# A change to a kernel

A Trainium2 kernel in raw Bass. Each change is traced through the code before it is run; then its result is given, and at the end why.

## The inputs

From the reference program:

~~~python
D_MODEL = 1024
BATCH = 1
SEQ = 512
DEPTH = 2
HEAD_DIM = 64
FOX_HEADS = 6
DIFF_HEADS = 4
DIFF_QK_DIM = 32
DIFF_V_DIM = 64
DSA_HEADS = 6
DSA_KV_DIM = 64
IDX_HEADS = 4
IDX_DIM = 64
DSA_TOPK = 256
ROPE_THETA = 500000.0
ROPE_FRACTION = 4
Q_BLOCK = 128
NORM_EPS = 1e-6
FFN_HIDDEN = -(-8 * D_MODEL // (3 * 256)) * 256
MIX_WIDTH = FOX_HEADS * HEAD_DIM + DIFF_HEADS * DIFF_V_DIM + DSA_HEADS * HEAD_DIM
SPLIT_SIZES = (
    FOX_HEADS * HEAD_DIM,
    FOX_HEADS * HEAD_DIM,
    FOX_HEADS * HEAD_DIM,
    FOX_HEADS,
    DIFF_HEADS * 2 * DIFF_QK_DIM,
    DIFF_HEADS * 2 * DIFF_QK_DIM,
    DIFF_HEADS * DIFF_V_DIM,
    DSA_HEADS * HEAD_DIM,
    DSA_KV_DIM,
    DSA_KV_DIM,
    IDX_HEADS * IDX_DIM,
    IDX_DIM,
    IDX_HEADS,
)
IN_WIDTH = sum(SPLIT_SIZES)
DEPTH_2 = 1
CHUNK = 64
LEFT_CHUNKS = 8
BAND = LEFT_CHUNKS + 1
ATTN_HEADS = 8
D_ATTN = ATTN_HEADS * HEAD_DIM
MAX_REL = 256
REL_FUTURE = CHUNK - 1
N_REL = REL_FUTURE + MAX_REL + 1
N_BRANCH = 2
def setup_inputs(seed=0):
    out = dict(first_inputs(seed))
    for name, value in second_inputs(seed + 1).items():
        if name != "x":
            out[name + "_2"] = value
    return out
def setup_inputs(seed=0):
    import zlib
    import numpy as np
    out = dict(_drawn_inputs(seed))
    spreads = {}
    factors = {'fox_qn': 5.565,
     'fox_kn': 5.888,
     'diff_qn': 3.655,
     'diff_kn': 3.068,
     'diff_subln': 3.412,
     'dsa_qn': 8.0,
     'dsa_kn': 5.714,
     'mix_norm_gain_2': 3.372,
     'b_gate_2': 5.967,
     'q_gain_2': 8.0,
     'k_gain_2': 8.0,
     'rel_bias_2': 3.531,
     'ssm_lambda_re_2': 64.0,
     'ssm_lambda_im_2': 3.157,
     'ssm_b_re_2': 3.153,
     'ssm_b_im_2': 3.804,
     'ssm_c_re_2': 3.437,
     'ssm_c_im_2': 3.564,
     'b_glu_2': 26.963,
     'group_bias_2': 35.522,
     'expert_bias_2': 36.451,
     'ffn_norm_gain_2': 5.537}
    for name, (base, spread) in spreads.items():
        noise = np.random.default_rng([zlib.crc32(name.encode()), seed]).standard_normal(out[name].shape)
        drawn = base * np.exp(spread * noise) if base else spread * noise
        out[name] = __import__('jax').numpy.asarray(drawn.astype(out[name].dtype))
    for name, factor in factors.items():
        out[name] = (out[name] * factor).astype(out[name].dtype)
    return out
~~~

## The kernel

This version passes the check below. Parts that the changes do not touch are left out, as marked.

~~~python
import math
from contextlib import ExitStack
import concourse.bass as bass
from concourse import mybir
F32 = mybir.dt.float32
F32R = mybir.dt.float32r
ALU = mybir.AluOpType
ACT = mybir.ActivationFunctionType
AX = mybir.AxisListType.X
P = 128
SEQ = 512
TB = SEQ // P
D = 1024
KD = D // P
DEPTH = 2
NORM_EPS = 1e-6
NEG = -1e30
TAKEN = -3e38
TAKEN_EDGE = -2e38
HEAD = 64
FOX = 6
DIFF = 4
DIFF_D = 32
DSA = 6
IDX = 4
# ... lines 26 to 38 left out
GROUPS, GROUP, STATE = 32, 16, 64
ST = GROUPS * STATE // P
SQT = SSM // P
PER = ST // SQT
MOE_G, MOE_E = 4, 4
EXPERTS = MOE_G * MOE_E
ROUTES = MOE_G + EXPERTS
CHOSEN = 2
# ... lines 47 to 49 left out
C_ID, C_TRI, C_ONE, C_CHUNK, C_CAUSAL = 0, P, 2 * P, 3 * P, 4 * P
C_ROPE = C_CAUSAL + SEQ
# ... lines 52 to 64 left out
    def __init__(self, nc, ctx):
        self.nc, self.ctx = nc, ctx
    def sb(self, name, shape, dt=F32, ctx=None):
        return (ctx or self.ctx).enter_context(self.nc.sbuf_tensor(name + self.tag, shape, dt))
    def psum(self, name, shape, ctx):
        return ctx.enter_context(self.nc.psum_tensor(name + self.tag, shape, F32))
    def sem(self, name, ctx):
        s = ctx.enter_context(self.nc.semaphore(name + self.tag))
        self.to_clear.append(s)
        return s
    def used_sems(self):
        old, self.to_clear = self.to_clear, []
# ... lines 77 to 83 left out
def chained(engine, sem):
    count = [0]
    def link(ins):
        count[0] += 1
        ins.then_inc(sem, 1)
        engine.wait_ge(sem, count[0])
    return link
# ... lines 91 to 106 left out
def transpose_split(core, name, src, hi, lo, tiles, gain=None, gain_dram=None, norm=False, ahead=None, rows=None):
# ... lines 108 to 110 left out
        gain_row = None
# ... lines 112 to 118 left out
        banks = [core.psum(f"{name}_ps{b}", [P, SEQ], st) for b in range(4)]
# ... lines 120 to 123 left out
        scaled = core.sem(f"{name}_scaled", st)
        turned = core.sem(f"{name}_turned", st)
        hi_done = core.sem(f"{name}_hi_done", st)
        lo_done = core.sem(f"{name}_lo_done", st)
# ... lines 128 to 191 left out
                def turn(k, t):
                    last = nc.tensor.transpose(banks[k % 4][:, t * P:(t + 1) * P], xs[:, t, k * P:(k + 1) * P], ident)
                    if t == TB - 1:
                        last.then_inc(turned, 1)
# ... lines 196 to 206 left out
    def __init__(self, core, name, chunk_dram, ctx):
        self.core, self.dram = core, chunk_dram
        self.loaded = [core.sem(f"{name}_chunk_in{c}", ctx) for c in range(2)]
        self.hi_done = core.sem(f"{name}_chunk_hi", ctx)
        self.lo_done = core.sem(f"{name}_chunk_lo", ctx)
# ... lines 212 to 220 left out
class NextNorm:
    def __init__(self, core, name, slots, gain_row, banks, ctx):
        self.core, self.slots, self.gain_row, self.banks = core, slots, gain_row, banks
        self.gain_in, self.squared, self.rooted, self.scaled, self.turned, self.hi_done, self.lo_done = (
            core.sem(f"{name}_{n}", ctx) for n in ("gain_in", "squared", "rooted", "scaled", "turned", "hi_done", "lo_done"))
    def load_gain(self, sp, gain_dram):
        sp.dma_start(self.gain_row, gain_dram).then_inc(self.gain_in, 16)
    def half(self, t, h):
        bank = self.banks[2 * (t % 2) + h][:].rearrange("p (k n) -> p k n", n=P)
        cut = (slice(None), slice(4 * h, 4 * h + 4), slice(t * P, (t + 1) * P))
        return bank, self.core.h_hi[cut], self.core.h_lo[cut]
    def square(self, act, t):
        if t >= 2:
            act.wait_ge(self.turned, 2 * (t - 1))
        self.core.nc.scalar.activation(self.slots[t % 2], self.core.x[:, t, :], ACT.Square,
                                       accum_out=self.core.norm_ss[:, t:t + 1]).then_inc(self.squared, 1)
    def root(self, pool, t):
        s_t = self.core.norm_ss[:, t:t + 1]
        pool.wait_ge(self.squared, t + 1)
        self.core.nc.gpsimd.tensor_scalar(s_t, s_t, 1.0 / D, NORM_EPS, ALU.mult, ALU.add).then_inc(self.rooted, 1)
        pool.wait_ge(self.rooted, 2 * t + 1)
        self.core.nc.gpsimd.tensor_tensor(self.core.norm_rstd[:, t:t + 1], s_t, self.core.norm_half[:, t:t + 1],
                                          ALU.pow).then_inc(self.rooted, 1)
    def scale(self, dve, t):
        if t == 0:
            dve.wait_ge(self.gain_in, 16)
        dve.wait_ge(self.rooted, 2 * t + 2)
        self.core.nc.vector.scalar_tensor_tensor(self.slots[t % 2], self.core.x[:, t, :], self.core.norm_rstd[:, t:t + 1],
                                                 self.gain_row, ALU.mult, ALU.mult).then_inc(self.scaled, 1)
    def turn(self, pe, t):
        pe.wait_ge(self.scaled, t + 1)
        if t >= 2:
            pe.wait_ge(self.lo_done, 2 * (t - 1))
        for h in range(2):
            for k in range(4):
                col = (4 * h + k) * P
                last = self.core.nc.tensor.transpose(self.banks[2 * (t % 2) + h][:, k * P:(k + 1) * P],
                                                     self.slots[t % 2][:, col:col + P], self.core.const[:, C_ID:C_ID + P])
            last.then_inc(self.turned, 1)
    def hi(self, act, t):
        for h in range(2):
            bank, hi, _ = self.half(t, h)
            act.wait_ge(self.turned, 2 * t + h + 1)
            self.core.nc.scalar.copy(hi, bank).then_inc(self.hi_done, 1)
    def lo(self, dve, t):
        for h in range(2):
# ... lines 267 to 272 stand in the diff
    old = core.used_sems()
    with ExitStack() as st:
        gu_hi, gu_lo = ([[part[1], part[0]], [core.sb(f"{name}_gu_{p}{m}", [P, KD * HID], F32R, ctx=st) for m in range(2)]]
                        for p, part in (("hi", core.w_hi), ("lo", core.w_lo)))
        raw_gu = core.raw[1], core.raw[0]
        raw_d = core.sb(f"{name}_raw_d", [P, HB, D], ctx=st)
        gain_row = core.sb(f"{name}_gain_row", [P, D], ctx=st)
# ... lines 280 to 287 left out
        hi_done = core.sem(f"{name}_w_hi_done", st)
        lo_done = core.sem(f"{name}_w_lo_done", st)
# ... lines 290 to 295 left out
        added = core.sem(f"{name}_added", st)
        NT = TB * (D // 512)
        norm = NextNorm(core, f"{name}_norm", [raw_d[:, n, :] for n in range(2)], gain_row[:],
                        [up_ps[m][b] for b in range(HB) for m in range(2)], st)
# ... lines 300 to 456 left out
def bcast(ap, shape):
    return ap.broadcast_to(shape)
# ... lines 459 to 473 left out
NORMED = (1, 2, 3, 4, 6, 7, 9, 10)
# ... lines 475 to 494 left out
def mixer(core, w, layer):
    nc = core.nc
    par, const, x = core.par, core.const, core.x
    h_hi, h_lo, w_hi, w_lo, w_raw = core.h_hi, core.h_lo, core.w_hi, core.w_lo, core.raw
    old = core.used_sems()
    HK = KD // 2
    HALF = MIX_WIDTH * KD // 2
    BLK = range(1, TB)
    with ExitStack() as st:
# ... lines 504 to 512 left out
        root = [core.sb(f"mix_root{p}", [P, TB * 8], ctx=st) for p in range(len(NORMED))]
        half = core.sb("mix_half", [P, TB * 16], ctx=st)
        rope_a = core.sb("rope_a", [P, 2 * TB * (IDX + 1) * ROPE64], ctx=st)
# ... lines 516 to 518 left out
        best = core.sb("topk_best", [P, TB, 8], ctx=st)
        prob = [core.sb(f"prob{i}", [P, (i + 1) * P], ctx=st) for i in range(TB)]
        prob_t = [core.sb(f"prob_t{s}", [P, SEQ], ctx=st) for s in range(2)]
        neg_max = core.sb("neg_max", [P, TB], ctx=st)
# ... lines 523 to 529 stand in the diff
        sub = [core.sb(f"subln_ss{m}", [P, TB * 2], ctx=st) for m in range(2)]
        s_ps = [core.psum(f"s_ps{b}", [P, SEQ], st) for b in range(3)]
        t_ps = [core.psum(f"t_ps{b}", [P, SEQ], st) for b in range(2)]
        o_ps = core.psum("o_ps", [P, TB * HEAD], st)
        fill = [core.psum(f"fill_ps{b}", [P, SEQ], st) for b in range(2)]
# ... lines 535 to 542 left out
        top = {i: work[:, offs[i]:offs[i] + (i + 1) * P] for i in BLK}
        ident = const[:, C_ID:C_ID + P]
        rope = const[:, C_ROPE:C_ROPE + TB * ROPE_COLS].rearrange("p (t c) -> p t c", t=TB)
        def sem(name):
            return core.sem(f"mix_{name}", st)
        par_in, w_loaded = sem("par_in"), [sem("w_in0"), sem("w_in1")]
        norm = NextNorm(core, "n2", [sqk[:].rearrange("p t d -> p (t d)")[:, n * D:(n + 1) * D] for n in range(2)],
                        fqk[:].rearrange("p t h d -> p (t h d)")[:, 0:D], [s_ps[0], s_ps[1], s_ps[2], t_ps[0]], st)
        hi_done, lo_done = sem("w_hi_done"), sem("w_lo_done")
        summed, evicted = sem("summed"), sem("evicted")
# ... lines 553 to 558 left out
        scored, maxed, exped, turned = sem("scored"), sem("maxed"), sem("exped"), sem("turned")
        pt_dve, pt_act, valued, stored, inverted = (sem(n) for n in ("pt_dve", "pt_act", "valued", "stored", "inverted"))
        dotted, lam_exped, mixed, sub_squared, sub_meaned, sub_rooted, sub_done = (
            sem(n) for n in ("dotted", "lam_exped", "mixed", "sub_squared", "sub_meaned", "sub_rooted", "sub_done"))
        ot_turned, ot_hi, ot_lo = sem("ot_turned"), sem("ot_hi"), sem("ot_lo")
        out_summed, added, chain = sem("out_summed"), sem("added"), sem("chain")
# ... lines 565 to 572 left out
        def bank(kind, i):
# ... lines 574 to 593 left out
        with nc.Block() as block:
# ... lines 595 to 704 left out
                def square(p):
                    v, heads, d = group(p)
                    act.wait_ge(evicted, TB * (NORMED[p] + 1))
                    if p:
                        act.wait_ge(sq_summed, p)
                    sq = squares[:, 0:TB * heads * d].rearrange("p (t h d) -> p t h d", t=TB, d=d)
                    nc.scalar.activation(sq, v, ACT.Square).then_inc(squared, 1)
# ... lines 712 to 810 left out
            def _(dve):
# ... lines 812 to 831 left out
                def normalise(p):
# ... lines 833 to 836 left out
                    if NORMED[p] >= 6:
# ... lines 838 to 841 left out
                        for h0, count, name in parts:
                            turn = v[:, :, h0:h0 + count, 0:d // 4]
# ... lines 844 to 870 left out
                def score_max(n):
# ... lines 872 to 875 left out
                    bias = top[i] if a >= DSA0 and i else const[:, C_ROPE - (i + 1) * P:C_ROPE]
# ... lines 877 to 881 left out
                def copy_pt(n):
# ... lines 883 to 886 left out
                    nc.vector.tensor_copy(prob_t[n % 2][:, 0:width], t_ps[n % 2][:, 0:width]).then_inc(pt_dve, 1)
                def store(a):
                    dve.wait_ge(valued, TB * (a + 1))
                    nc.vector.reciprocal(inv_sum[:], row_sum[a % 2][:]).then_inc(inverted, 1)
# ... lines 891 to 897 left out
                    nc.vector.tensor_tensor(dst, o_ps[:].rearrange("p (t d) -> p t d", t=TB),
                                            bcast(inv_sum[:].unsqueeze(2), [P, TB, HEAD]), ALU.mult).then_inc(stored, 1)
                dve.wait_ge(par_in, 48)
# ... lines 901 to 907 stand in the diff
                s0 = PAR["diff_subln"]
                link(nc.vector.tensor_scalar(sub_gain[:], par[:, s0:s0 + HEAD], core.lam_init[:, 1:2], None, ALU.mult))
                dve.wait_ge(evicted, 2 * TB)
                fb = par[:, PAR["fox_fb"]:PAR["fox_fb"] + FOX].unsqueeze(1)
                nc.vector.tensor_tensor(z[:], idx[:, :, IDX_W + IDX:IDX_ALL], bcast(fb, [P, TB, FOX]), ALU.add).then_inc(zed, 1)
# ... lines 913 to 916 left out
                nc.vector.scalar_tensor_tensor(lf[:], z[:], 0.0, e[:], ALU.min, ALU.subtract).then_inc(lf_done, 1)
# ... lines 918 to 1102 left out
                def out(m):
                    g, t, c = m // 8, m % 8 // 2, m % 2
                    s = (MIX_IN + g) % 2
                    b = claim("out", m)
                    if m % 8 == 0:
                        pe.wait_ge(ot_lo, 2 * g + 2)
                        pe.wait_ge(lo_done, split(MIX_IN + g, 1))
                    w_k = [ww[s][:].rearrange("p (k n) -> p k n", k=2) for ww in (w_hi, w_lo)]
                    for k in range(2):
                        for n, (aw, ww) in enumerate(((o_hi, w_k[0]), (o_lo, w_k[0]), (o_hi, w_k[1]))):
                            last = nc.tensor.matmul(b[:], aw[:, 2 * g + k, t * P:(t + 1) * P], ww[:, k, c * 512:(c + 1) * 512],
                                                    start=k == 0 and n == 0, stop=k == 1 and n == 2)
                    last.then_inc(out_summed, 1)
# ... lines 1116 to 1171 left out
G_BIAS, PAR2_COLS = 0, ROUTES
F_GATE, F_GLU, F_D, FEATURE_COLS = 0, 2 * D // P, 2 * D // P + SQT, 2 * D // P + 2 * SQT
# ... lines 1174 to 1187 left out
POWERS = CH + 1
# ... lines 1189 to 1197 left out
def second_mixer(core, w):
    nc = core.nc
    const, par2, feature2 = core.const, core.par2, core.feature2
    h_hi, h_lo, w_hi, w_lo, w_raw = core.h_hi, core.h_lo, core.w_hi, core.w_lo, core.raw
    old = core.used_sems()
    HALF = W2_COLS * KD // 2
    with ExitStack() as st:
# ... lines 1205 to 1207 left out
        root = [core.sb(f"root2_{p}", [P, TB * 4], ctx=st) for p in range(4)]
# ... lines 1209 to 1224 left out
        gate1a = core.sb("gate1a", [P, 4 * SEQ], ctx=st)
# ... lines 1226 to 1228 left out
        rel_bias = core.sb("rel_bias", [P, 4 * SEQ], ctx=st)
        glu_in = core.sb("glu_in", [P, SQT, SEQ], ctx=st)
        units23 = core.sb("units23", [P, 4 * SEQ], F32R, ctx=st)
        s_lo = core.sb("s_lo", [P, SQT, SEQ], F32R, ctx=st)
        banks = [core.psum(f"bank2_{b}", [P, SEQ], st) for b in range(8)]
        fill, s_ps, t_ps, o_ps = banks[0:2], banks[2:5], banks[5:7], banks[7]
# ... lines 1235 to 1248 left out
        wide = spare_x(0, 2304).rearrange("p (i d c) -> p i d c", i=ST, d=POWERS)
# ... lines 1250 to 1254 left out
        bias = [rel_bias[:, SEQ * s:SEQ * (s + 1)] for s in range(2)]
# ... lines 1256 to 1259 left out
        prob = [probs[:, P * (i * (i + 1) // 2):P * ((i + 1) * (i + 2) // 2)] for i in range(TB)]
# ... lines 1261 to 1276 left out
        def sem(name):
            return core.sem(f"two_{name}", st)
# ... lines 1279 to 1282 left out
        hi_done, lo_done, summed = sem("w_hi_done"), sem("w_lo_done"), sem("summed")
        u_out, qkv_out, gate_out, glu_out, a_gated, s_gated, added = (
            sem(n) for n in ("u_out", "qkv_out", "gate_out", "glu_out", "a_gated", "s_gated", "added"))
        mults, exped0, halved, sined, scaled, diag_set, b_out, v_made, in_made, chain = (
            sem(n) for n in ("step_mult", "rate_exped", "angle", "sined", "b_scaled", "diag_set", "b_out", "out_made", "in_made", "chain"))
# ... lines 1288 to 1294 left out
        bias_done, scored, maxed, exped, turned = (sem(n) for n in ("bias_done", "scored", "maxed", "exped", "turned"))
        pt_dve, pt_act, valued, inverted, stored = (sem(n) for n in ("pt_dve", "pt_act", "valued", "inverted", "stored"))
        z_hi, z_lo, glued, zg, s_hi_done, s_lo_done = (sem(n) for n in ("z_hi", "z_lo", "glued", "zg", "s_hi_done", "s_lo_done"))
# ... lines 1298 to 1303 stand in the diff
            order += [("unit", REL_UNIT_AT[n])] if n in REL_UNIT_AT else []
# ... lines 1305 to 1310 left out
        def bank(kind, i):
# ... lines 1312 to 1333 left out
        with nc.Block() as block:
            @block.sync
            def _(sp):
                def load(c):
                    if c >= 3:
                        sp.wait_ge(lo_done, split(c - 2, 1))
                    sp.dma_start(w_raw[c % 2][:], w["w_two"][c]).then_inc(w_loaded[c % 2], 16)
                sp.dma_start(lam[:], w["lambda2"]).then_inc(rates_in, 16)
                for n in range(2):
                    sp.dma_start(step[n * STATE:(n + 1) * STATE, :],
                                 w["log_step2"][n].partition_broadcast(STATE)).then_inc(rates_in, 16)
# ... lines 1345 to 1351 left out
                def zero_rows(first, last):
# ... lines 1353 to 1358 stand in the diff
                save_u(0)
# ... lines 1360 to 1374 left out
                for i in range(CH):
                    rows = slice(i * GROUP, (i + 1) * GROUP)
# ... lines 1377 to 1381 left out
                for j in range(HEADS2):
# ... lines 1383 to 1385 left out
                    if j == 1:
# ... lines 1387 to 1392 left out
                        sp.dma_start(glu_in[:], core.y_save.rearrange("(f p) n -> p f n", p=P)).then_inc(y_back, 16)
# ... lines 1394 to 1398 left out
                sp.wait_ge(x_out, 16)
# ... lines 1400 to 1407 stand in the diff
                    s = c % 2
                    cols = slice(h * HALF, (h + 1) * HALF)
                    pool.wait_ge(hi_done, split(c, h))
                    nc.gpsimd.tensor_tensor(w_lo[s][:, cols], w_raw[s][:, cols], w_hi[s][:, cols].bitcast(F32),
                                            ALU.subtract).then_inc(lo_done, 1)
                def norm_root(p):
                    pool.wait_ge(sq_summed, p + 1)
                    nc.gpsimd.tensor_scalar(root[p][:], root[p][:], 1.0 / HEAD, NORM_EPS, ALU.mult, ALU.add).then_inc(rooted, 1)
                    pool.wait_ge(rooted, 2 * p + 1)
                    nc.gpsimd.tensor_tensor(root[p][:], root[p][:], half[:], ALU.pow).then_inc(rooted, 1)
# ... lines 1418 to 1478 left out
                            split_lo(21 + f // 4, h)
# ... lines 1480 to 1485 stand in the diff
                    s = c % 2
                    cols = slice(h * HALF, (h + 1) * HALF)
                    if h == 0:
                        if c >= 2:
                            act.wait_ge(w_loaded[s], 16 * (c // 2))
                            act.wait_ge(summed, sums[last_of(c - 2)])
                    nc.scalar.copy(w_hi[s][:, cols], w_raw[s][:, cols]).then_inc(hi_done, 1)
                def evict_u(f):
                    act.wait_ge(summed, sums["u", f])
                    nc.scalar.copy(u_t[:, f, :].rearrange("p (i n) -> p i n", i=CH),
                                   bank("u", f)[:].rearrange("p (n i) -> p i n", i=CH)).then_inc(u_out, 1)
# ... lines 1497 to 1503 left out
                def evict_gate(f):
# ... lines 1505 to 1510 left out
                    nc.scalar.activation(gate(f), bank("gate", f)[:], ACT.Identity,
                                         bias=feature2[:, F_GATE + f:F_GATE + f + 1]).then_inc(gate_out, 1)
                def square(p):
                    act.wait_ge(qkv_out, TB * (p + 1))
                    if p:
                        act.wait_ge(sq_summed, p)
                    nc.scalar.activation(squares[:].rearrange("p (t d) -> p t d", t=TB), heads_of(p), ACT.Square).then_inc(squared, 1)
# ... lines 1518 to 1520 left out
                def evict_unit(u):
# ... lines 1522 to 1527 left out
                    nc.scalar.activation(unit_in[u % 2], bank("unit", u)[:], ACT.Copy,
                                         scale=gain_t[:, u % 2:u % 2 + 1]).then_inc(unit_out, 1)
                def exp(n):
# ... lines 1531 to 1536 left out
                    nc.scalar.activation(prob[i], s_ps[n % 3][:, 0:(i + 1) * P], ACT.Exp, bias=neg_max[:, i:i + 1],
                                         scale=-1.0, accum_out=row_sum[a % 2][:, i:i + 1]).then_inc(exped, 1)
# ... lines 1539 to 1614 left out
                for n in range(REL_LAST + 1):
# ... lines 1616 to 1631 left out
                    if n in REL_GLU:
                        f = REL_GLU[n]
                        act.wait_ge(summed, sums["glu", f])
                        nc.scalar.activation(glu_in[:, f, :], bank("glu", f)[:], ACT.Identity,
                                             bias=feature2[:, F_GLU + f:F_GLU + f + 1]).then_inc(glu_out, 1)
# ... lines 1637 to 1661 left out
                for f in range(KD):
                    act.wait_ge(merged, f + 1)
                    nc.scalar.copy(m_hi[:, f, :], gate(f)).then_inc(m_hi_done, 1)
                    if f in (3, 7):
                        for h in range(2):
                            split_hi(21 + f // 4, h)
# ... lines 1668 to 1673 stand in the diff
                def tt(out, a, b, op):
                    link(nc.vector.tensor_tensor(out, a, b, op))
# ... lines 1676 to 1885 left out
                for f in range(KD):
# ... lines 1887 to 1889 left out
                    if f >= SQT:
# ... lines 1891 to 1893 left out
                        nc.vector.tensor_tensor(s_lo[:, k, :].rearrange(by_token, i=CH), z[:, k, :].rearrange(by_phase, i=CH),
                                                s_hi[:, k, :].bitcast(F32).rearrange(by_token, i=CH), ALU.subtract).then_inc(s_lo_done, 1)
                for f in range(KD):
                    dve.wait_ge(gate_done, KD + f + 1)
                    dve.wait_ge(summed, sums["brs", f])
                    nc.vector.tensor_tensor(gate(8 + f), bank("brs", f)[:], gate(8 + f), ALU.mult).then_inc(s_gated, 1)
                    if f >= 2:
                        dve.wait_ge(m_hi_done, f - 1)
                        nc.vector.tensor_tensor(m_lo[:, f - 2, :], gate(f - 2), m_hi[:, f - 2, :].bitcast(F32), ALU.subtract).then_inc(m_lo_done, 1)
                for f in (KD - 2, KD - 1):
                    dve.wait_ge(m_hi_done, f + 1)
                    nc.vector.tensor_tensor(m_lo[:, f, :], gate(f), m_hi[:, f, :].bitcast(F32), ALU.subtract).then_inc(m_lo_done, 1)
                dve.wait_ge(x_back, 16 * 2 * TB)
                for n in range(4 * TB):
                    c, t = divmod(n, TB)
# ... lines 1909 to 1914 stand in the diff
                    n = place[kind, i]
                    if n >= 2:
                        pe.wait_ge(*emptied_by(*order[n - 2]))
                    return bank(kind, i)
                def three(b, aw, ww, start, stop, swap=False):
                    for n, (x, y) in enumerate(((0, 0), (1, 0), (0, 1))):
                        lhs, rhs = (ww[y], aw[x]) if swap else (aw[x], ww[y])
# ... lines 1922 to 1925 left out
                def features(kind, f, c, col, acts, kd, k0, k1):
# ... lines 1927 to 1930 left out
                    ww = w_of(c, kd)
# ... lines 1932 to 1936 left out
                def tokens(kind, n, c, t, acts):
                    b = claim(kind, n)
                    pe.wait_ge(lo_done, split(c, 1))
                    ww = w_of(c, KD)
# ... lines 1941 to 2087 left out
                    features("brs", f, W2_S[f // 4], (f % 4) * P, (s_hi, s_lo), SQT, 0, SQT)
# ... lines 2089 to 2094 stand in the diff
        self.gu = [core.sb(f"moe_raw_gu{s}", [P, KD, 2 * HID], ctx=ctx) for s in range(2)]
        self.down = [core.sb(f"moe_raw_d{s}", [P, HB, D], ctx=ctx) for s in range(2)]
        self.gu_in = [[core.sem(f"moe_gu_in{s}{h}", ctx) for h in range(2)] for s in range(2)]
        self.down_in = [core.sem(f"moe_d_in{s}", ctx) for s in range(2)]
# ... lines 2099 to 2105 left out
    def ahead(self, sp):
        for s in range(2):
# ... lines 2108 to 2123 stand in the diff
        extra = core.sb("route_extra", [P, 3, EXPERTS], ctx=st)
# ... lines 2125 to 2170 stand in the diff
                for t in range(TB):
                    for b in range(t + 1):
                        m = C_TRI if b == t else C_ONE
                        last = nc.tensor.matmul(before_ps[:, t * EXPERTS:(t + 1) * EXPERTS], const[:, m:m + P],
                                                mask[:, 2, b, :], start=b == 0, stop=b == t)
# ... lines 2176 to 2185 stand in the diff
                nc.scalar.activation(prob, prob, ACT.Exp).then_inc(exped, 1)
            @block.vector
            def _(dve):
                link = chained(dve, chain)
                def tt(o, a, b, op):
# ... lines 2191 to 2235 stand in the diff
                for n in range(2, TB):
                    link(nc.vector.scalar_tensor_tensor(more, count_ps[:], 1.0 * n * P, more, ALU.is_gt, ALU.add))
                link(nc.vector.tensor_tensor_scan(upto, const[:, C_ONE:C_ONE + EXPERTS], more, 0.0, ALU.mult, ALU.add))
                tt(spill, upto, more, ALU.subtract)
                link(nc.vector.scalar_tensor_tensor(spill, spill, 1.0 * P, const[:, C_SPILL:C_SPILL + EXPERTS], ALU.mult, ALU.add))
# ... lines 2241 to 2248 left out
                link(nc.vector.tensor_reduce(slot_f[:], mask[:, 0:CHOSEN], AX, ALU.add))
                link(nc.vector.tensor_copy(slot[:], slot_f[:]))
                shape = [1, SPILLS, EXPERTS]
# ... lines 2252 to 2258 stand in the diff
        gu_hi = [core.sb(f"moe_gu_hi{s}", [P, KD, 2 * HID], F32R, ctx=st) for s in range(2)]
        gu_lo = [core.sb(f"moe_gu_lo{s}", [P, KD, 2 * HID], F32R, ctx=st) for s in range(2)]
        d_hi = [core.sb(f"moe_d_hi{s}", [P, HB, D], F32R, ctx=st) for s in range(2)]
        d_lo = [core.sb(f"moe_d_lo{s}", [P, HB, D], F32R, ctx=st) for s in range(2)]
# ... lines 2263 to 2268 left out
        y = [rows[:, s, :] for s in range(2)]
        xb = [rows[:, 2 + s, :] for s in range(2)]
        xt_ps = [core.psum(f"moe_xt_ps{h}", [P, SEQ], st) for h in range(2)]
        up_ps = [core.psum(f"moe_up_ps{s}", [P, 2 * HID], st) for s in range(2)]
# ... lines 2273 to 2278 stand in the diff
        xt_lo_done = core.sem("moe_xt_lo_done", st)
# ... lines 2280 to 2295 left out
        with nc.Block() as block:
# ... lines 2297 to 2317 left out
            def _(act):
# ... lines 2319 to 2391 left out
                y_half(BLOCKS - 1)
# ... lines 2393 to 2398 stand in the diff
                        dve.wait_ge(xt_hi_done, 2 * b + h + 1)
                        nc.vector.tensor_tensor(xt_lo[s][:, h * HK:(h + 1) * HK, :],
                                                xt_ps[h][:].rearrange("p (k n) -> p k n", k=HK),
                                                xt_hi[s][:, h * HK:(h + 1) * HK, :].bitcast(F32),
                                                ALU.subtract).then_inc(xt_lo_done, 1)
                def w_lo(b, h):
                    s = b % 2
                    dve.wait_ge(gu_hi_done, 2 * b + h + 1)
                    nc.vector.tensor_tensor(gu_lo[s][:, h * HK:(h + 1) * HK, :], w_moe.gu[s][:, h * HK:(h + 1) * HK, :],
                                            gu_hi[s][:, h * HK:(h + 1) * HK, :].bitcast(F32),
                                            ALU.subtract).then_inc(gu_lo_done, 1)
# ... lines 2410 to 2414 left out
                def down_lo(b):
                    s = b % 2
                    dve.wait_ge(d_hi_done, b + 1)
                    nc.vector.tensor_tensor(d_lo[s][:], w_moe.down[s][:], d_hi[s][:].bitcast(F32),
                                            ALU.subtract).then_inc(d_lo_done, 1)
# ... lines 2420 to 2425 left out
                def y_half(b):
# ... lines 2427 to 2430 left out
                        dve.wait_ge(y_out[s], 16 * (b // 2))
# ... lines 2432 to 2437 stand in the diff
                        y_half(b - 2)
# ... lines 2439 to 2506 left out
def combine(core, share, slot, out):
    nc = core.nc
    x = core.x
    old = core.used_sems()
    with ExitStack() as st:
        got = [[core.sb(f"moe_got{n}{t}", [P, D], ctx=st) for t in range(TB)] for n in range(CHOSEN)]
        fetched = [[core.sem(f"moe_fetched{n}{t}", st) for t in range(TB)] for n in range(CHOSEN)]
        added = core.sem("moe_added", st)
        stored = core.sem("stored", st)
        out_t = out.rearrange("a (t p) d -> p (a t) d", p=P)
        with nc.Block() as block:
# ... lines 2518 to 2536 left out
            def _(sp):
                for t in range(TB):
                    sp.wait_ge(added, CHOSEN * (t + 1))
                    sp.dma_start(out_t[:, t, :], x[:, t, :]).then_inc(stored, 16)
                sp.wait_ge(stored, 16 * TB)
def second_block(core, w, out, pers):
    nc = core.nc
    x = core.x
    with ExitStack() as blk:
        second_mixer(core, w)
        pers.close()
        old = core.used_sems()
        with ExitStack() as b:
            rows = core.sb("moe_rows", [P, TB, D], ctx=b)
            share = core.sb("moe_share", [P, CHOSEN, TB], ctx=b)
# ... lines 2552 to 2565 stand in the diff
        core = Core(nc, ctx)
        core.x = core.sb("x", [P, TB, D])
# ... lines 2568 to 2573 stand in the diff
        core.u_save = nc.dram_tensor("u_save", [SSM, SEQ], F32, kind="Internal").ap()
        core.y_save = nc.dram_tensor("y_save", [SSM, SEQ], F32, kind="Internal").ap()
        core.spread = nc.dram_tensor("spread", [SSM, SPREAD], F32, kind="Internal").ap()
        core.moe_out = nc.dram_tensor("moe_out", [SLOTS, D], F32, kind="Internal").ap()
        pers = ctx.enter_context(ExitStack())
        core.h_hi, core.h_lo = (core.sb(f"h_{n}", [P, KD, SEQ], F32R, ctx=pers) for n in ("hi", "lo"))
        core.w_hi, core.w_lo = ([core.sb(f"w_{n}{s}", [P, KD * MIX_WIDTH], F32R, ctx=pers) for s in range(2)] for n in ("hi", "lo"))
        core.raw = [core.sb(f"w_raw{s}", [P, KD * MIX_WIDTH], ctx=pers) for s in range(2)]
# ... lines 2582 to 2585 left out
        core.tag = ""
        second_block(core, w, out, pers)
        core.clear()
def load_and_norm(core, w):
    nc = core.nc
    with ExitStack() as st:
# ... lines 2592 to 2594 left out
        slots = [core.sb(f"n1_slot{n}", [P, D], ctx=st) for n in range(2)]
        gain_row = core.sb("n1_gain_row", [P, D], ctx=st)
        norm = NextNorm(core, "n1", [s[:] for s in slots], gain_row[:], [core.psum(f"n1_ps{b}", [P, SEQ], st) for b in range(4)], st)
# ... lines 2598 to 2683 left out
    w_in = []
# ... lines 2685 to 2687 left out
    w_in = np.concatenate(w_in, 1)
# ... lines 2689 to 2738 left out
~~~

## The check

Each version is built for the chip and then run in the instruction-level simulator with its race detector on. The run must end, and the outputs must be finite and agree with the reference within bounds. A version can fail by a data race, a semaphore race, a deadlock, NaN or inf, wrong values, a read of memory that it has not written, or a refusal by the build. The simulator fills memory that was never written with NaN and refuses most reads of bytes that still belong to an earlier tile. The race detector takes semaphore waits and drains, with what follows from them, as order. Queue order serves between TensorE's matmuls and transposes, except in the row-tile case below; on another engine it does not order a compute instruction's write after an earlier compute instruction's read, whatever the distance. It also counts as data races, when nothing orders them, two engines on one PSUM bank and 32-partition quadrant, reads included; two matmuls from different row tiles of one tiling mode into one bank and quadrant; and two Pool instructions in which different Q7 cores both read or both write the same 16 partitions, the cores being counted from each operand's start partition. A wait on an engine's compute instruction covers its earlier compute instructions. Most reads of SBUF or PSUM bytes last written under another tensor's name are refused, padding included.

## Change 1, to the kernel above

~~~diff
--- before.py
+++ after.py
@@ -267,6 +267,39 @@
             bank, hi, lo = self.half(t, h)
             dve.wait_ge(self.hi_done, 2 * t + h + 1)
             self.core.nc.vector.tensor_tensor(lo, bank, hi.bitcast(F32), ALU.subtract).then_inc(self.lo_done, 1)
+class RouteNorm(NextNorm):
+    def __init__(self, core, name, slots, gain_row, banks, turned_rows, logit_ps, ctx):
+        super().__init__(core, name, slots, gain_row, banks, ctx)
+        self.turned_rows, self.logit_ps = turned_rows, logit_ps
+        self.weights = core.sb(f"{name}_route", [P, KD, ROUTES], ctx=ctx)
+        self.saved, self.weights_in, self.summed = (core.sem(f"{name}_{n}", ctx) for n in ("saved", "route_in", "summed"))
+    def keep_rows(self, sp, t):
+        sp.wait_ge(self.scaled, t + 1)
+        sp.dma_start(self.core.h_save[t * P:(t + 1) * P, :], self.slots[t % 2]).then_inc(self.saved, 16)
+    def square(self, act, t):
+        if t >= 2:
+            act.wait_ge(self.saved, 16 * (t - 1))
+        super().square(act, t)
+    def out(self, act, t):
+        for h in range(2):
+            act.wait_ge(self.turned, 2 * t + h + 1)
+            if t >= 2:
+                act.wait_ge(self.summed, t - 1)
+            bank = self.banks[2 * (t % 2) + h][:].rearrange("p (k n) -> p k n", n=P)
+            self.core.nc.scalar.copy(self.turned_rows[t % 2][:, 4 * h:4 * h + 4, :], bank).then_inc(self.lo_done, 1)
+    def logits(self, pe, t):
+        pe.wait_ge(self.lo_done, 2 * t + 2)
+        if t == 0:
+            pe.wait_ge(self.weights_in, 16)
+        for k in range(KD):
+            last = self.core.nc.tensor.matmul(self.logit_ps[:, t * ROUTES:(t + 1) * ROUTES], self.turned_rows[t % 2][:, k, :],
+                                              self.weights[:, k, :], start=k == 0, stop=k == KD - 1)
+        last.then_inc(self.summed, 1)
+    def biased(self, dve):
+        dve.wait_ge(self.summed, TB)
+        bias = bcast(self.core.par2[:, G_BIAS:G_BIAS + ROUTES].unsqueeze(1), [P, TB, ROUTES])
+        self.core.nc.vector.tensor_tensor(self.core.logit[:], self.logit_ps[:, 0:TB * ROUTES].rearrange("p (t r) -> p t r", t=TB),
+                                          bias, ALU.add)
 def feed_forward(core, name, groups, w_gate, w_up, w_down, next_chunk, next_gain):
     nc = core.nc
     x, hi, lo = core.x, core.h_hi, core.h_lo
@@ -523,7 +556,7 @@
         spare = core.sb("mix_spare", [P, 8], ctx=st)
         row_sum = [core.sb(f"row_sum{s}", [P, TB], ctx=st) for s in range(2)]
         inv_sum = core.sb("inv_sum", [P, TB], ctx=st)
-        prod = core.sb("lam_prod", [P, 2, DIFF_D], ctx=st)
+        prod = rope_a[:, 0:2 * DIFF_D].rearrange("p (m d) -> p m d", m=2)
         dots = core.sb("lam_dots", [P, 2], ctx=st)
         lam = core.sb("lam", [P, 1], ctx=st)
         sub_gain = core.sb("subln_gain", [P, HEAD], ctx=st)
@@ -901,7 +934,7 @@
                 for m in range(2):
                     a, b = PAR[f"diff_lq{m + 1}"], PAR[f"diff_lk{m + 1}"]
                     link(nc.vector.tensor_tensor(prod[:, m, :], par[:, a:a + DIFF_D], par[:, b:b + DIFF_D], ALU.mult))
-                nc.vector.tensor_reduce(dots[:], prod[:], AX, ALU.add).then_inc(dotted, 1)
+                nc.vector.tensor_reduce(dots[:], prod, AX, ALU.add).then_inc(dotted, 1)
                 dve.wait_ge(lam_exped, 1)
                 link(nc.vector.tensor_tensor(lam[:], dots[:, 1:2], dots[:, 0:1], ALU.subtract))
                 link(nc.vector.tensor_tensor(lam[:], lam[:], core.lam_init[:, 0:1], ALU.subtract))
@@ -1298,6 +1331,9 @@
         gate_done, at_turned, at_hi, at_lo, merged, m_hi_done, m_lo_done = (
             sem(n) for n in ("gate_done", "at_turned", "at_hi", "at_lo", "merged", "m_hi_done", "m_lo_done"))
         emptied = sem("emptied")
+        norm = RouteNorm(core, "m2", [gate1a[:, n * D:(n + 1) * D] for n in range(2)], rel_bias[:, 0:D], banks[2:6],
+                         [glu_in[:].rearrange("p f n -> p (f n)")[:, n * D:(n + 1) * D].rearrange("p (k n) -> p k n", k=KD) for n in range(2)],
+                         banks[6], st)
         order = [("u", f) for f in range(SQT)] + [("qkv", n) for n in range(6 * TB)]
         order += [("gate", f) for f in range(EARLY_GATES)] + [("unit", 0), ("unit", 1)]
         for n in range(REL_LAST + 1):
@@ -1353,6 +1389,7 @@
                     for b in range(first, min(last, BLOCKS)):
                         sp.dma_start(core.moe_in[b * P:(b + 1) * P, :], w["zero"].partition_broadcast(P)).then_inc(emptied, 16)
                 load(2)
+                sp.dma_start(norm.weights[:].rearrange("p k n -> p (k n)"), w["w_route2"]).then_inc(norm.weights_in, 16)
                 sp.dma_start(par2[:], w["params2"].partition_broadcast(P)).then_inc(par_in, 16)
                 sp.dma_start(feature2[:], w["feature2"]).then_inc(par_in, 16)
                 load(3)
@@ -1400,8 +1437,12 @@
                 for t in range(TB):
                     for c in range(2):
                         sp.dma_start(x_old[t][c], core.x_save[:, t * D + c * 512:t * D + (c + 1) * 512]).then_inc(x_back, 16)
+                norm.load_gain(sp, w["ffn_gain2"].partition_broadcast(P))
                 for c in range(19, W2_CHUNKS):
                     load(c)
+                for t in range(TB):
+                    norm.keep_rows(sp, t)
+                sp.wait_ge(norm.saved, 16 * TB)
             @block.gpsimd
             def _(pool):
                 def split_lo(c, h):
@@ -1480,6 +1521,8 @@
                 for c in (23, 24):
                     for h in range(2):
                         split_lo(c, h)
+                for t in range(TB):
+                    norm.root(pool, t)
             @block.scalar
             def _(act):
                 def split_hi(c, h):
@@ -1668,6 +1711,12 @@
                 for c in (23, 24):
                     for h in range(2):
                         split_hi(c, h)
+                for t in range(TB):
+                    act.wait_ge(added, 3 * TB + t + 1)
+                    norm.square(act, t)
+                    if t >= 1:
+                        norm.out(act, t - 1)
+                norm.out(act, TB - 1)
             @block.vector
             def _(dve):
                 link = chained(dve, chain)
@@ -1909,6 +1958,10 @@
                     dve.wait_ge(summed, sums["out", n])
                     nc.vector.tensor_tensor(core.x[:, t, c * 256:(c + 1) * 256], bank("out", n)[:, 0:256],
                                             x_old[t][c // 2][:, (c % 2) * 256:(c % 2 + 1) * 256], ALU.add).then_inc(added, 1)
+                    if c == 3 and t >= 1:
+                        norm.scale(dve, t - 1)
+                norm.scale(dve, TB - 1)
+                norm.biased(dve)
             @block.tensor
             def _(pe):
                 def claim(kind, i):
@@ -2089,6 +2142,12 @@
                 pe.wait_ge(m_lo_done, KD)
                 for n in range(4 * TB):
                     tokens("out", n, W2_OUT[n // TB], n % TB, (m_hi, m_lo))
+                    if n == 4 * TB - 2:
+                        norm.turn(pe, 0)
+                norm.logits(pe, 0)
+                for t in range(1, TB):
+                    norm.turn(pe, t)
+                    norm.logits(pe, t)
 class ExpertWeights:
     def __init__(self, core, w, ctx):
         self.w = w
@@ -2108,16 +2167,9 @@
             for h in range(2):
                 self.load_gu(sp, s, s, h)
             self.load_down(sp, s, s)
-def route(core, w, hi, lo, share, slot, spill_of, old):
+def route(core, w, rows, w_moe, four, one, slot, spill_of, old):
     nc = core.nc
     with ExitStack() as st:
-        raw = core.sb("route_raw", [P, KD, ROUTES], ctx=st)
-        whi = core.sb("route_hi", [P, KD, ROUTES], F32R, ctx=st)
-        wlo = core.sb("route_lo", [P, KD, ROUTES], F32R, ctx=st)
-        logit_t = core.sb("route_logit_t", [ROUTES, SEQ], ctx=st)
-        logit = core.sb("route_logit", [P, TB, ROUTES], ctx=st)
-        four = core.sb("route_four", [P, 8, TB, MOE_G], ctx=st)
-        one = core.sb("route_one", [P, 7, TB], ctx=st)
         grid = core.sb("route_grid", [P, TB, MOE_G, MOE_E], ctx=st)
         mask = core.sb("route_mask", [P, 3, TB, EXPERTS], ctx=st)
         place = core.sb("route_place", [P, 2, TB, EXPERTS], ctx=st)
@@ -2125,46 +2177,29 @@
         slot_f = core.sb("route_slot_f", [P, CHOSEN, TB], ctx=st)
         spill_f = core.sb("route_spill_f", [1, SPILLS, EXPERTS], ctx=st)
         spill_n = core.sb("route_spill_n", [1, SPILLS], ctx=st)
-        t_ps = core.psum("route_t_ps", [ROUTES, SEQ], st)
-        ps = core.psum("route_ps", [P, TB * ROUTES], st)
         before_ps = core.psum("route_before_ps", [P, TB * EXPERTS], st)
         count_ps = core.psum("route_count_ps", [P, EXPERTS], st)
-        w_in = core.sem("route_w_in", st)
-        hi_done = core.sem("route_hi_done", st)
-        lo_done = core.sem("route_lo_done", st)
-        summed = core.sem("route_summed", st)
-        copied = core.sem("route_copied", st)
-        turned = core.sem("route_turned", st)
+        rows_in = core.sem("route_rows_in", st)
         shifted = core.sem("route_shifted", st)
         exped = core.sem("route_exped", st)
         masked = core.sem("route_masked", st)
         counted = core.sem("route_counted", st)
         chain = core.sem("route_chain", st)
-        const = core.const
+        const, logit = core.const, core.logit
         g_exp, one_g, pos, e_sel, prob, one_1, one_2, left = (four[:, n] for n in range(8))
-        g_max, g_prob, best, e_max, e_sum, p1, p2 = (one[:, n] for n in range(7))
+        top, best = one[:, 0], one[:, 2]
         with nc.Block() as block:
             @block.sync
             def _(sp):
-                sp.dma_start(raw[:].rearrange("p k n -> p (k n)"), w["w_route2"]).then_inc(w_in, 16)
+                sp.dma_start(rows[:], core.h_save.rearrange("(t p) d -> p t d", p=P)).then_inc(rows_in, 16)
+                w_moe.ahead(sp)
+                sp.wait_ge(rows_in, 16)
             @block.gpsimd
             def _(pool):
                 for s in old:
                     nc.gpsimd.sem_clear(s)
             @block.tensor
             def _(pe):
-                pe.wait_ge(lo_done, 1)
-                n = 0
-                for k in range(KD):
-                    for aw, ww in ((hi, whi), (lo, whi), (hi, wlo)):
-                        last = nc.tensor.matmul(t_ps[:], ww[:, k, :], aw[:, k, :], start=n == 0, stop=n == 3 * KD - 1)
-                        n += 1
-                last.then_inc(summed, 1)
-                pe.wait_ge(copied, 1)
-                for t in range(TB):
-                    last = nc.tensor.transpose(ps[:, t * ROUTES:(t + 1) * ROUTES], logit_t[:, t * P:(t + 1) * P],
-                                               const[0:ROUTES, C_ID:C_ID + ROUTES])
-                last.then_inc(turned, 1)
                 pe.wait_ge(masked, 1)
                 for t in range(TB):
                     nc.tensor.matmul(count_ps[:], const[:, C_ONE:C_ONE + P], mask[:, 2, t, :], start=t == 0, stop=t == TB - 1)
@@ -2176,10 +2211,6 @@
                 last.then_inc(counted, 1)
             @block.scalar
             def _(act):
-                act.wait_ge(w_in, 16)
-                nc.scalar.copy(whi[:], raw[:]).then_inc(hi_done, 1)
-                act.wait_ge(summed, 1)
-                nc.scalar.copy(logit_t[:], t_ps[:]).then_inc(copied, 1)
                 act.wait_ge(shifted, 1)
                 nc.scalar.activation(g_exp, g_exp, ACT.Exp).then_inc(exped, 1)
                 act.wait_ge(shifted, 2)
@@ -2191,45 +2222,30 @@
                     link(nc.vector.tensor_tensor(o, a, b, op))
                 def wide(v):
                     return bcast(v.unsqueeze(2), [P, TB, MOE_G])
-                dve.wait_ge(hi_done, 1)
-                nc.vector.tensor_tensor(wlo[:], raw[:], whi[:].bitcast(F32), ALU.subtract).then_inc(lo_done, 1)
-                dve.wait_ge(turned, 1)
-                bias = bcast(core.par2[:, G_BIAS:G_BIAS + ROUTES].unsqueeze(1), [P, TB, ROUTES])
-                tt(logit[:], ps[:].rearrange("p (t r) -> p t r", t=TB), bias, ALU.add)
                 rank = bcast(const[:, C_RANK:C_RANK + 4].unsqueeze(1), [P, TB, 4])
-                def first_best(o, v, top):
+                def first_best(o, v):
                     link(nc.vector.tensor_reduce(top, v, AX, ALU.max))
                     tt(pos, v, wide(top), ALU.is_equal)
                     tt(pos, pos, rank, ALU.mult)
                     link(nc.vector.tensor_reduce(best, pos, AX, ALU.max))
                     tt(o, pos, wide(best), ALU.is_equal)
                 g_logit = logit[:, :, 0:MOE_G]
-                first_best(one_g, g_logit, g_max)
-                nc.vector.tensor_tensor(g_exp, g_logit, wide(g_max), ALU.subtract).then_inc(shifted, 1)
+                first_best(one_g, g_logit)
+                nc.vector.tensor_tensor(g_exp, g_logit, wide(top), ALU.subtract).then_inc(shifted, 1)
+                dve.wait_ge(shifted, 1)
                 e_logit = logit[:, :, MOE_G:ROUTES].rearrange("p t (g e) -> p t g e", g=MOE_G)
                 chosen = bcast(one_g.unsqueeze(3), [P, TB, MOE_G, MOE_E])
                 tt(grid[:], e_logit, chosen, ALU.mult)
                 link(nc.vector.tensor_reduce(e_sel, grid[:].rearrange("p t g e -> p t e g"), AX, ALU.add))
-                link(nc.vector.tensor_reduce(e_max, e_sel, AX, ALU.max))
-                nc.vector.tensor_tensor(prob, e_sel, wide(e_max), ALU.subtract).then_inc(shifted, 1)
-                dve.wait_ge(exped, 2)
-                link(nc.vector.tensor_reduce(e_sum, prob, AX, ALU.add))
-                link(nc.vector.reciprocal(e_sum, e_sum))
-                tt(prob, prob, wide(e_sum), ALU.mult)
-                first_best(one_1, prob, p1)
-                link(nc.vector.scalar_tensor_tensor(left, one_1, -2.0, prob, ALU.mult, ALU.add))
-                first_best(one_2, left, p2)
+                first_best(one_1, e_sel)
+                nc.vector.tensor_tensor(prob, e_sel, wide(top), ALU.subtract).then_inc(shifted, 1)
+                dve.wait_ge(shifted, 2)
+                link(nc.vector.scalar_tensor_tensor(left, one_1, NEG, e_sel, ALU.mult, ALU.add))
+                first_best(one_2, left)
                 for n, picked in enumerate((one_1, one_2)):
                     tt(mask[:, n].rearrange("p t (g e) -> p t g e", g=MOE_G), chosen,
                        bcast(picked.unsqueeze(2), [P, TB, MOE_G, MOE_E]), ALU.mult)
                 nc.vector.tensor_tensor(mask[:, 2], mask[:, 0], mask[:, 1], ALU.add).then_inc(masked, 1)
-                link(nc.vector.tensor_reduce(g_prob, g_exp, AX, ALU.add))
-                link(nc.vector.reciprocal(g_prob, g_prob))
-                tt(e_sum, p1, p2, ALU.add)
-                link(nc.vector.reciprocal(e_sum, e_sum))
-                tt(g_prob, g_prob, e_sum, ALU.mult)
-                tt(share[:, 0], p1, g_prob, ALU.mult)
-                tt(share[:, 1], p2, g_prob, ALU.mult)
                 dve.wait_ge(counted, 1)
                 more, upto, spill = (extra[:, n] for n in range(3))
                 link(nc.vector.tensor_scalar(more, count_ps[:], 1.0 * P, None, ALU.is_gt))
@@ -2252,7 +2268,7 @@
                 tt(spill_f[:], bcast(upto[0:1].unsqueeze(1), shape), bcast(const[0:1, C_COUNT:C_COUNT + SPILLS].unsqueeze(2), shape), ALU.is_le)
                 link(nc.vector.tensor_reduce(spill_n[:], spill_f[:], AX, ALU.add))
                 link(nc.vector.tensor_scalar(spill_of[:], spill_n[:], EXPERTS - 1.0, None, ALU.min))
-def experts(core, w_moe, rows, slot, spill_of):
+def experts(core, w_moe, rows, slot, spill_of, four, one, share):
     nc = core.nc
     HK, HD = KD // 2, D // 2
     with ExitStack() as st:
@@ -2273,6 +2289,7 @@
         ht_ps = core.psum("moe_ht_ps", [P, HB * P], st)
         down_ps = [core.psum(f"moe_down_ps{c}", [P, HD], st) for c in range(2)]
         scattered = core.sem("moe_scattered", st)
+        chain = core.sem("moe_share_chain", st)
         x_in = [core.sem(f"moe_x_in{s}", st) for s in range(2)]
         x_turned = core.sem("moe_x_turned", st)
         xt_hi_done = core.sem("moe_xt_hi_done", st)
@@ -2393,6 +2410,23 @@
                 store_y(BLOCKS - 1)
             @block.vector
             def _(dve):
+                def shares():
+                    link = chained(dve, chain)
+                    g_exp, pos, prob, one_1, one_2 = (four[:, n] for n in (0, 2, 4, 5, 6))
+                    g_prob, e_sum, p1, p2 = (one[:, n] for n in (1, 4, 5, 6))
+                    link(nc.vector.tensor_reduce(e_sum, prob, AX, ALU.add))
+                    link(nc.vector.reciprocal(e_sum, e_sum))
+                    link(nc.vector.tensor_tensor(prob, prob, bcast(e_sum.unsqueeze(2), [P, TB, MOE_G]), ALU.mult))
+                    for picked, p_of in ((one_1, p1), (one_2, p2)):
+                        link(nc.vector.tensor_tensor(pos, prob, picked, ALU.mult))
+                        link(nc.vector.tensor_reduce(p_of, pos, AX, ALU.max))
+                    link(nc.vector.tensor_reduce(g_prob, g_exp, AX, ALU.add))
+                    link(nc.vector.reciprocal(g_prob, g_prob))
+                    link(nc.vector.tensor_tensor(e_sum, p1, p2, ALU.add))
+                    link(nc.vector.reciprocal(e_sum, e_sum))
+                    link(nc.vector.tensor_tensor(g_prob, g_prob, e_sum, ALU.mult))
+                    link(nc.vector.tensor_tensor(share[:, 0], p1, g_prob, ALU.mult))
+                    link(nc.vector.tensor_tensor(share[:, 1], p2, g_prob, ALU.mult))
                 def x_lo(b):
                     s = b % 2
                     for h in range(2):
@@ -2432,6 +2466,7 @@
                     nc.vector.tensor_copy(y[s][:, HD:D], down_ps[1][:]).then_inc(y_dve, 1)
                 for h in range(2):
                     w_lo(0, h)
+                shares()
                 x_lo(0)
                 for b in range(BLOCKS):
                     if b >= 2:
@@ -2552,14 +2587,10 @@
             slot = core.sb("moe_slot", [P, CHOSEN, TB], mybir.dt.int32, ctx=b)
             spill_of = core.sb("moe_spill_of", [1, SPILLS], mybir.dt.int32, ctx=b)
             w_moe = ExpertWeights(core, w, b)
-            with ExitStack() as r:
-                hi = core.sb("e_hi", [P, KD, SEQ], F32R, ctx=r)
-                lo = core.sb("e_lo", [P, KD, SEQ], F32R, ctx=r)
-                gain_row = core.sb("moe_gain_row", [P, D], ctx=r)
-                transpose_split(core, "m2", x, hi, lo, KD, norm=True, ahead=w_moe.ahead,
-                                rows=(rows, gain_row, w["ffn_gain2"].partition_broadcast(P)))
-                route(core, w, hi, lo, share, slot, spill_of, old)
-            experts(core, w_moe, rows, slot, spill_of)
+            four = core.sb("route_four", [P, 8, TB, MOE_G], ctx=b)
+            one = core.sb("route_one", [P, 7, TB], ctx=b)
+            route(core, w, rows, w_moe, four, one, slot, spill_of, old)
+            experts(core, w_moe, rows, slot, spill_of, four, one, share)
             combine(core, share, slot, out)
 def build(nc, w, out):
     with ExitStack() as ctx:
@@ -2568,6 +2599,8 @@
         core.const = core.sb("const", [P, C_COLS])
         core.par2 = core.sb("par2", [P, PAR2_COLS])
         core.feature2 = core.sb("feature2", [P, FEATURE_COLS])
+        core.logit = core.sb("route_logit", [P, TB, ROUTES])
+        core.h_save = nc.dram_tensor("h_save", [SEQ, D], F32, kind="Internal").ap()
         core.norm_ss, core.norm_rstd, core.norm_half = (core.sb(f"norm_{n}", [P, TB]) for n in ("ss", "rstd", "half"))
         core.moe_in = nc.dram_tensor("moe_in", [SLOTS, D], F32, kind="Internal").ap()
         core.x_save = nc.dram_tensor("x_save", [P, TB * D], F32, kind="Internal").ap()
~~~

### Trace

1. Hunks in order.
- `RouteNorm`: adds `keep_rows`, `out`, `logits`, `biased` and an overriding `square`; semaphores `saved`, `weights_in`, `summed`; SBUF `weights`.
- `mixer`: `prod` becomes a view of `rope_a[:, 0:64]`; the reduce reads `prod`.
- `second_mixer`: `norm` uses slots in `gate1a`, gain row `rel_bias[:, 0:D]`, transpose banks `banks[2:6]`, `turned_rows` in `glu_in`, logits in `banks[6]`.
- SP: loads route weights and gain, runs `keep_rows` for t = 0..3, waits `saved` ≥ 64.
- Pool: `root`. ACT: `square`, `out`. DVE: `scale`, `biased`. PE: `turn`, `logits`.
- `route`: loses its logit matmuls and softmax; loads `rows` from `h_save`; calls `w_moe.ahead`; `first_best` uses one `top`.
- `experts`: `shares()` on DVE with a new `chain` semaphore.
- `second_block`, `build`: `four`, `one` outlive `route`; new `core.logit`, `h_save`.

2. Can the new waits deadlock? `added` counts n+1 after add n, with c, t = divmod(n, 4).
- ACT `square(t)` waits `added` ≥ 13+t, the add with c = 3 for token block t.
- DVE order: add12, add13, scale0, add14, scale1, add15, scale2, scale3, biased.
- PE order: out 0..14, turn0, out15, logits0, turn1, logits1, and so on.
- scale0 needs root0, which needs square0, which needs add12. All can complete. turn0 needs scale0.
- out15's `claim` waits for the emptier of order[n-2], add13, which precedes scale0.
- add15 needs out15, behind turn0 only. logits0 needs `lo_done` ≥ 2 from ACT out(0). ACT order is sq0, sq1, out0, so out0 needs add13 and turn0.
- scale2 needs square2, which needs `added` ≥ 15, `saved` ≥ 16 (keep_rows(0), after scale0) and `turned` ≥ 2.
- square3 needs `saved` ≥ 32, `turned` ≥ 4 and `added` ≥ 16. turn1 follows logits0 and needs scale1.
- out(2) waits `summed` ≥ 1, out(3) waits `summed` ≥ 2; turn2 waits `lo_done` ≥ 2, turn3 waits ≥ 4.
- SP reaches `keep_rows` after the weight loads, whose waits on the mixer's `lo_done` come from Pool's `split_lo`, issued ahead of `root`.

No cycle forms.

3. Semaphore `saved`. Four DMAs each add 16, and ACT waits at the intermediate values 16 (t = 2) and 32 (t = 3). Can different increments meet the wait at 16?
- keep_rows(0) is issued after `sp.wait_ge(self.scaled, 1)`, keep_rows(1) after `scaled` ≥ 2.
- Between them SP has no wait on `saved`. scale1 depends on root1, square1 and `gain_in`. square1 has t < 2 and so skips `act.wait_ge(self.saved, ...)`.
- Nothing therefore places the completion of DMA 0 before the issue of DMA 1, and both may be in flight.
- The Trainium skill, "DMA: Bandwidth & Descriptors", states that each DMA engine posts its own +1. It warns that with two DMAs in flight on one semaphore the count can be filled by the later DMA's early completions while the earlier one is unfinished.
- So `act.wait_ge(self.saved, 16)` can be met by DMA 1 alone or by a mix, for example 8 + 8.
- After that wait, square2 writes `slots[0]`, which DMA 0 reads. The other wait, `turned` ≥ 2, covers only the PE reads of the slot.

The wait is ambiguous, and the absence of ordering is a property of the code, not of one schedule.

4. The wait at 32, t = 3. DMA 2 needs scale2, hence square2, hence `saved` ≥ 16 only. scale2 does not depend on square3's wait, so DMA 2 can be in flight beside DMA 1 when ACT waits for 32. That wait is ambiguous as well. The final `sp.wait_ge(norm.saved, 64)` asks for the full total and is sound.

5. Transpose banks 2..5 and logit bank 6. These are the former `s_ps` and `t_ps`; the "out" sums use `bank(kind, i)`, and `claim` waiting on order[n-2] matches the two `fill` banks 0 and 1. The body of `bank` is left out. turn0 waits `scaled` ≥ 1, which covers every earlier DVE instruction and, through `rooted` and `squared`, every earlier ACT instruction, so the earlier readers of banks 2..6 are finished. Within the norm, ACT out(t) waits `turned` ≥ 2t+h+1, incremented on the last transpose into that bank. turn(t+2) waits `lo_done` ≥ 2(t+1), both copies of out(t). `biased` waits `summed` ≥ 4 before touching bank 6. The bank accesses are ordered.

6. Accumulation in bank 6. Each t writes columns 20t..20t+19 with `start=k == 0`. The Trainium skill, "PSUM — Partial Sum Buffer", states that a first matmul clears the bits over the bank but not the data. The groups run one after another, so the finished sums stay readable. Both operands are F32, with contraction 128 and 20 moving columns.

7. Slots in `gate1a`, 2048 columns, two slots of 1024. square0 writes after `added` ≥ 13. That add follows the DVE `m_lo` reads of `gate(f)` and, through their `m_hi_done` waits, the ACT copies. Which `gate(f)` lie in `gate1a` is left out.

8. `turned_rows` in `glu_in`: [P, SQT, SEQ] with SQT = 4 gives 2048 columns, two rows of 1024. out(t) for t ≥ 2 waits `summed` ≥ t-1, covering logits(t-2), the reader of the same row. logits(t) waits `lo_done` ≥ 2t+2 for both halves.

9. `load_gain` writes `rel_bias[:, 0:1024]` with no wait of its own. It stands behind the `x_old` reloads; the SP waits before those are left out, so the order against the readers of `bias[0]` and `bias[1]` cannot be decided from the printed lines.

10. `prod` in `rope_a`. The two products are linked. The reduce increments `dotted`, and DVE then waits `lam_exped` ≥ 1 before later work. The ACT wait on `dotted` and the other writers of `rope_a` are left out.

11. `route`. `logit` is written by `biased` in the previous block. `top` is read by the `g_exp` subtract, then `dve.wait_ge(shifted, 1)` precedes its rewrite; `dve.wait_ge(shifted, 2)` does the same for `prob`. DVE no longer waits on `exped`, but it touches neither `g_exp` nor `prob` afterwards in this block. `left` = e_sel − 1e30 at the winner, which is finite and loses the second round. The order of `e_sel` equals that of the softmax, so the same experts are chosen.

12. `shares()`. `prob` holds exp(e_sel − max), is normalised, and p1, p2 are the maxima of `prob` times the one-hot masks. `g_prob` is 1/Σ`g_exp`. p1 ≥ 1/4, so the reciprocal is finite. Every step is linked, and the values match the removed code.

13. Weighing. No deadlock or value fault appears in the printed lines. The `rel_bias` write of step 9 and the `rope_a` view of step 10 rest on unseen lines and remain only possible. The printed fault is `act.wait_ge(self.saved, 16 * (t - 1))`, on a semaphore shared by DMAs that are not ordered with each other. It could surface as a data race between DMA 0's read of `slots[0]` and square2's write, but the ambiguous wait is met before that write. The forecast is a semaphore race on `saved`.

Verdict before the run: it fails with a semaphore race (chance of passing: 17 in 100).

### Result

The version failed with a semaphore race.

~~~text
SemaphoreRace: Activation (I-13099) waits for semaphore $242 m2_saved >= 16, which can be met by SP (I-12312) (incremented it to 16) and also by SP (I-12314) (incremented it to 32): on hardware the wait may pass after either.
~~~

## Trying a fix

Step 3 found this fault. The message's I-12312 and I-12314, both on SP, raise $242 `m2_saved` to 16 and 32: they are `keep_rows` DMAs 0 and 1. ACT's `saved` >= 16 belongs to `square(2)`. The repair must order these completions; an SP wait before each issue also cures step 4.

~~~diff
--- before.py
+++ after.py
@@ -276,4 +276,6 @@
     def keep_rows(self, sp, t):
         sp.wait_ge(self.scaled, t + 1)
+        if t >= 1:
+            sp.wait_ge(self.saved, 16 * t)
         sp.dma_start(self.core.h_save[t * P:(t + 1) * P, :], self.slots[t % 2]).then_inc(self.saved, 16)
     def square(self, act, t):
~~~

SP now issues DMA t only after all 16t increments of the earlier ones, so the thresholds 16 and 32 each have one meaning. The new waits depend only on DMAs already issued, so they add no cycle, and no semaphore or memory is added. What remains is a data race that the first fault may have hidden. A pass is likely. Chance of passing: 80 in 100.

The patched version passed the check.

The run confirms that the wait removes the semaphore race and that no further fault stops the check; it was not run on a chip. The patch cures the fault but adds more order than needed: stores from different slots can no longer overlap, though only the reuse of one slot needs order. Keeping that overlap would take one semaphore per slot, in `__init__`, `keep_rows`, `square` and the final SP wait. So the sentence above that the repair must order these completions is too strict: with separate semaphores DMAs 0 and 1 may complete in either order.

## Why change 1 failed

The rule comes from the Trainium skill, "DMA: Bandwidth & Descriptors": each DMA engine posts its own +1, so two DMAs in flight on one semaphore can fill a partial count together. Before the change there was no `keep_rows` store and no `saved` wait. A chip is exposed too: the `Square` of t = 2 could overwrite `slots[0]` while the first store still reads it, corrupting `h_save` (not run).

The trace in hindsight. Step 3 decided it, and it holds. Step 1 is wrong to say that `route` loses its softmax: both `Exp` activations stay there, and only the sums, reciprocals and products move to `shares()`; the forecast does not rest on this. Step 4's wait at 32 is the same fault, which the message does not report; the SP wait removes it as well. The patched version keeps the `load_gain` into `rel_bias` (step 9) and the `rope_a` view (step 10), so the check finds no race in either. Steps 2, 5, 7, 9 and 10 rested on left-out lines (`bank`, `emptied_by`, `gate`, SP and ACT waits); the 2048 columns of step 8 rested on SQT = 4, inferred, since SSM is not printed.

To carry over. When a change adds several DMAs that increment one semaphore and an engine waits for less than their full total, check whether a later DMA can be issued before the counted ones have completed and before that wait has passed. If it can, give each in-flight slot its own semaphore, issue the later DMA only after that wait has passed, or make the issuing engine wait for the earlier DMAs first, which gives up their overlap.
